# A change to a kernel

A Trainium2 kernel in raw Bass. Each change is traced through the code before it is run; then its result is given, and at the end why.

## The inputs

From the reference program:

~~~python
D_MODEL = 1024
BATCH = 1
SEQ = 256
DEPTH = 1
LRU_WIDTH = 1024
LRU_BLOCKS = 16
LRU_BLOCK_W = LRU_WIDTH // LRU_BLOCKS
CONV_WIDTH = 4
LRU_C = 8.0
HEAD_DIM = 64
N_Q_HEADS = 16
N_KV_HEADS = 4
Q_PER_KV = N_Q_HEADS // N_KV_HEADS
ATTN_WIDTH = N_Q_HEADS * HEAD_DIM
KV_WIDTH = N_KV_HEADS * HEAD_DIM
WINDOW = 128
BLOCK = 128
ROPE_THETA = 10000.0
D_FF = 2816
MACARON_SCALE = 0.5
NORM_EPS = 1e-6
MASK_VALUE = -1e30
IN_WIDTH = 2 * LRU_WIDTH + ATTN_WIDTH + 2 * KV_WIDTH + 2 * D_MODEL
IN_SPLITS = (
    LRU_WIDTH,
    2 * LRU_WIDTH,
    2 * LRU_WIDTH + ATTN_WIDTH,
    2 * LRU_WIDTH + ATTN_WIDTH + KV_WIDTH,
    2 * LRU_WIDTH + ATTN_WIDTH + 2 * KV_WIDTH,
    2 * LRU_WIDTH + ATTN_WIDTH + 2 * KV_WIDTH + D_MODEL,
)
DEPTH_2 = 2
CONV_WIDTH_2 = 512
CONV_GROUPS = 8
CONV_K = 3
MLA_HEADS = 8
MLA_Q_LORA = 256
MLA_KV_LORA = 128
MLA_NOPE = 64
MLA_ROPE = 32
MLA_V = 64
MLA_QK = MLA_NOPE + MLA_ROPE
DIL_PATTERNS = ((128, 1), (512, 4), (2048, 16))
DIL_HEADS = 8
def setup_inputs(seed=0):
    out = dict(first_inputs(seed))
    for name, value in second_inputs(seed + 1).items():
        if name != "x":
            out[name + "_2"] = value
    return out
def setup_inputs(seed=0):
    import zlib
    import numpy as np
    out = dict(_drawn_inputs(seed))
    spreads = {}
    factors = {'lru_b_a': 8.0,
     'lru_b_x': 8.0,
     'attn_sinks': 2.697,
     'ffn2_post_g': 3.133,
     'norm_g_2': 4.304,
     'b_gate_2': 4.319,
     'conv_b_2': 25.754,
     'q_a_norm_g_2': 8.0,
     'kv_a_norm_g_2': 8.0,
     'mla_q_norm_g_2': 8.0,
     'mla_k_norm_g_2': 8.0,
     'dil_q_norm_g_2': 30.447,
     'dil_k_norm_g_2': 30.14}
    for name, (base, spread) in spreads.items():
        noise = np.random.default_rng([zlib.crc32(name.encode()), seed]).standard_normal(out[name].shape)
        drawn = base * np.exp(spread * noise) if base else spread * noise
        out[name] = jnp.asarray(drawn.astype(out[name].dtype))
    for name, factor in factors.items():
        out[name] = (out[name] * factor).astype(out[name].dtype)
    return out
~~~

## The kernel

This version passes the check below. Parts that the changes do not touch are left out, as marked.

~~~python
import math
from contextlib import ExitStack
import concourse.bass as bass
import numpy as np
from concourse import mybir
F32 = mybir.dt.float32
F32R = mybir.dt.float32r
ALU = mybir.AluOpType
ACT = mybir.ActivationFunctionType
AX = mybir.AxisListType
P = 128
SEQ = 256
TOK = SEQ // P
D = 1024
KD = D // P
D_FF = 2816
FF_STEP = 256
FF_STEPS = D_FF // FF_STEP
# ... lines 19 to 24 left out
HEAD = 64
# ... lines 26 to 36 left out
DILATIONS = (1, 4, 16)
DIL_BACK = 128
CONV2 = 3
W2 = 512
# ... lines 41 to 46 stand in the diff
FFN1_AT = 0
MIX_AT = FFN1_AT + FFN_TILES
FFN2_AT = MIX_AT + MIX_TILES
LAYER_AT = FFN2_AT + FFN_TILES
# ... lines 51 to 55 left out
def slot_windows():
    wins = [(s, 0, ALL_TILES, 0) for s in range(BASE_SLOTS)]
    wins += [(4, 0, MIX_AT + 32, 0), (5, 0, MIX_AT + 32, 0), (6, 0, MIX_AT + 32, 0), (7, MIX_AT, MIX_AT + 32, MIX_AT),
             (6, MIX_AT + 56, layer_at(0) + 51, MIX_AT + 52), (7, MIX_AT + 56, FFN2_AT + 4, MIX_AT + 52),
# ... lines 60 to 62 left out
        at, after = layer_at(layer), layer_at(layer + 1)
# ... lines 64 to 95 left out
def At(base, layer=0, per=0):
    return base + layer * per
class Steps:
    def __init__(self, eng, sem):
        self.eng, self.sem, self.n = eng, sem, 0
    def mark(self, ins):
        ins.then_inc(self.sem, 1)
        self.n += 1
    def sync(self):
        self.eng.wait_ge(self.sem, self.n)
    def link(self, ins):
        self.mark(ins)
        self.sync()
# ... lines 109 to 123 left out
def block_program(nc, x, weights, consts, params1, gains, lru_w, layer_params, gate_bias, selectors, out):
    ctx = ExitStack()
    with ctx:
        def sb(name, shape, dt=F32):
            return ctx.enter_context(nc.sbuf_tensor(name, shape, dt))
        def sem(name):
            return ctx.enter_context(nc.semaphore(name))
# ... lines 131 to 139 left out
        res = sb("res", [P, TOK, D])
        norm = sb("norm", [P, TOK, D])
# ... lines 142 to 149 left out
        probs = sb("probs", [P, 1024])
# ... lines 151 to 161 left out
        def view(at, *shape):
            n = int(np.prod(shape))
            assert at + n <= ARENA, (at, shape)
            flat = arena[:, at:at + n]
# ... lines 166 to 183 left out
        xc = view(12064, KD, SEQ)
        lru_a = view(14112, KD, SEQ)
        lru_i = view(16160, KD, SEQ)
        lru_e = view(18208, KD, SEQ)
# ... lines 188 to 190 left out
        gelu = norm[:, :, :].rearrange("p t (f s) -> p (t f) s", s=SEQ)
# ... lines 192 to 203 left out
        ga_t = view(11520, 3, TOK, D)
# ... lines 205 to 211 left out
        merged2 = view(17664, TOK, D)
        merge_tmp2 = view(17664 + 2048, TOK, 512)
        ff_b = view(11008, TOK, FF_STEP)
        pre_rows = [view(2304, D), view(3328, D), view(2304, D), view(5888, D), view(9472, D)]
# ... lines 216 to 221 left out
        psum = ctx.enter_context(nc.psum_tensor("psum", [P, 8, 512], F32))
# ... lines 223 to 232 left out
        def wide(b, n):
            return psum[:, b:8, :].rearrange("p b n -> p (b n)")[:, 0:n]
# ... lines 235 to 240 left out
        weights_used = sem("weights_used")
# ... lines 242 to 253 left out
        dve_step = sem("dve_step")
# ... lines 255 to 257 left out
        first_rows_done = sem("first_rows_done")
# ... lines 259 to 261 left out
        post_squares = sem("post_squares")
# ... lines 263 to 287 left out
        q_copied_b = sem("q_copied_b")
        sink_done = sem("sink_done")
        half_swish = sem("half_swish")
        ri_ready = sem("ri_ready")
# ... lines 292 to 302 stand in the diff
        lru_hi = sem("lru_hi")
        lru_lo = sem("lru_lo")
        heads_ready = sem("heads_ready")
        heads_turned = sem("heads_turned")
# ... lines 307 to 337 left out
        (F_KV, F_Q0, F_Q1, F_XB0, F_XB1, F_GATE0, F_GATE1, F_R0, F_I0, F_GL0, F_R1, F_I1, F_GL1, F_GA0,
# ... lines 339 to 341 left out
        def freed(fill, layer=None):
            fills = FILLS1 if layer is None else FILLS2
            who = fills[fill]
            n = fills[:fill + 1].count(who)
            if layer is None:
                return FREED[who], n
            return FREED[who], At(FILLS1.count(who) + n, layer, FILLS2.count(who))
# ... lines 349 to 366 left out
        def _(pool):
# ... lines 368 to 370 left out
            def inverse_root(at, n, width, done, factor=1.0):
                nonlocal jobs
                jobs = jobs + 1
                pool.tensor_scalar(mean[:, 0:n], squares[:, at:at + n],
                                   1.0 / (width * factor ** 2), EPS / factor ** 2,
                                   ALU.mult, ALU.add).then_inc(mean_ready, 1)
                pool.wait_ge(mean_ready, jobs)
                pool.tensor_tensor(rstd[:, at:at + n], mean[:, 0:n], power[:, 0:n], ALU.pow).then_inc(done, 1)
            def pre_root(n, tok):
                pool.wait_ge(squares_ready, TOK * n + tok + 1)
                inverse_root(tok, 1, D, rstd_ready)
                pool.wait_ge(rstd_ready, TOK * n + tok + 1)
            def post_root(n, tok):
# ... lines 384 to 413 stand in the diff
            for l in range(LAYERS):
                if l:
                    for tok in range(TOK):
# ... lines 417 to 434 left out
        def _(act):
            step = Steps(act, act_step)
            next_tile = 0
            def split_hi(t):
                if FREE_AT[t]:
                    act.wait_ge(weights_used, FREE_AT[t])
                act.wait_ge(raw_loaded[t % RAW], 16 * (t // RAW + 1))
                act.activation(slot(t)[0], raw[:, t % RAW, :], ACT.Copy).then_inc(hi_ready, 1)
            def refill(done, most=2):
                nonlocal next_tile
# ... lines 445 to 448 left out
            def pre_square(n, tok):
# ... lines 450 to 453 left out
                act.activation(norm[:, tok, :], res[:, tok, :], ACT.Square,
                               accum_out=squares[:, tok:tok + 1]).then_inc(squares_ready, 1)
            def post_square(n, tok, last):
                if tok == 0:
# ... lines 458 to 464 stand in the diff
                    act.wait_ge(norm_turned, 4 * n + 2 * tok + b + 1)
                    act.activation(x_hi[:, 4 * b:4 * b + 4, tok * P:(tok + 1) * P],
                                   psum[:, 4 + 2 * tok + b, :].rearrange("p (k s) -> p k s", s=P), ACT.Copy
# ... lines 468 to 470 left out
            def bank_copies(dst, f0, src, scale, done):
                for b in range(2):
                    act.activation(dst[:, f0 + 2 * b:f0 + 2 * b + 2, :].rearrange("p f s -> p (f s)"),
                                   src[:, 512 * b:512 * (b + 1)], ACT.Copy, scale=scale).then_inc(done, 1)
# ... lines 475 to 478 left out
            def swish(f, i, tok, base):
                if tok == 0:
                    act.wait_ge(gate_done, FF_STEPS * f + i + 1)
                else:
                    act.wait_ge(weights_used, gate_tile(base, i) + 4)
# ... lines 484 to 486 left out
                act.activation(ff_t[:, tok, :], psum[:, gate_bank(i, tok), 0:FF_STEP], ACT.Tanh, scale=0.5
                               ).then_inc(swish_tanh, 1)
            def hidden_copy(f, i, toks):
                act.wait_ge(hidden_turned, hidden_count(f, i, toks))
                cols = slice(toks[0] * P, (toks[-1] + 1) * P)
# ... lines 492 to 494 left out
            def block1_scales():
                act.wait_ge(small_loaded, 32)
                act.activation(sel_r[:, :], sel_stage, ACT.Copy)
                step.link(act.activation(soft[:, 0, :], par[:, B_LAM:B_LAM + KD], ACT.Abs))
                act.activation(soft[:, 1, :], soft[:, 0, :], ACT.Exp, scale=-1.0).then_inc(abs_exp, 1)
            def ffn(f, base):
# ... lines 501 to 544 left out
                post_square(2 * f, 0, base + FFN_TILES)
# ... lines 546 to 554 left out
                post_square(2 * f, 1, base + FFN_TILES)
# ... lines 556 to 559 left out
            def exps(u, rows):
                act.wait_ge(max_ready, u)
                for n, (lo, hi, col) in enumerate(rows):
                    ins = act.activation(probs[:, lo:hi], probs[:, lo:hi], ACT.Exp,
# ... lines 564 to 568 left out
            def chunk_done(at):
                act.wait_ge(weights_used, at)
# ... lines 571 to 574 left out
            act.activation(scores_max[:, 0:1], power[:, 0:1], ACT.Tanh)
# ... lines 576 to 597 left out
            def sink_part(u):
                qt, heads = UNITS1[u]
                cols = slice(qt * Q_HEADS + min(heads), qt * Q_HEADS + min(heads) + len(heads))
                act.activation(sink_exp[:, cols], sum_recip[:, cols], ACT.Exp).then_inc(sink_done, 1)
            act.wait_ge(fold_ready, 2)
            def lru_half(half):
                fs = slice(4 * half, 4 * half + 4)
                act.wait_ge(lru_ready, half + 1)
                act.activation(y1_hi[:, fs, :], gelu[:, fs, :], ACT.Copy, scale=0.5).then_inc(lru_hi, 1)
            def tanh_part(half, which):
                act.wait_ge(ri_ready, 2 * half + which + 1)
                fill = (F_R0, F_I0, F_R1, F_I1)[2 * half + which]
                dst = lru_i if which else lru_a
                for j in range(4):
                    f = 4 * half + j
                    ins = act.activation(dst[:, f, :], pair(fill)[:, j // 2, (j % 2) * SEQ:(j % 2 + 1) * SEQ],
                                         ACT.Tanh, scale=0.5, bias=half_bias[:, which * KD + f:which * KD + f + 1])
                ins.then_inc(act_freed, 1)
            for c in range(2, MIX_CHUNKS - 2):
                t = At(MIX_AT + 4 * c)
                u = c - 6
                if c == 5:
                    act.wait_ge(qk_turned, 1)
                    act.activation(q_t[:, 0:4, :].rearrange("p a s -> p (a s)"), wide(4, 1024), ACT.Copy,
                                   scale=HEAD ** -0.5).then_inc(q_copied, 1)
# ... lines 623 to 625 left out
                if c == 10:
                    act.wait_ge(sqrt_arg, 1)
                    flat = lru_e.rearrange("p f s -> p (f s)")
                    act.activation(flat, flat, ACT.Sqrt, scale=0.25).then_inc(sqrt_done, 1)
                if c == 9:
                    act.wait_ge(tl_ready, 1)
                    for f in range(KD):
                        ins = act.activation(lru_a[:, f, :], lru_a[:, f, :], ACT.Exp, scale=c4[:, f:f + 1],
# ... lines 634 to 645 left out
                if c in (6, 7):
                    h = c - 6
                    act.activation(gelu[:, 4 * h:4 * h + 4, :],
                                   pair(F_GATE0 + h).rearrange("p b (f s) -> p (b f) s", s=SEQ), ACT.Copy
                                   ).then_inc(act_freed, 1)
# ... lines 651 to 656 stand in the diff
                                   pair((F_GL0, F_GL1, F_GA0, F_GA1)[j]), ACT.Tanh, scale=0.5).then_inc(act_freed, 1)
                if c == 5:
                    act.wait_ge(qk_turned, 2)
                    act.activation(k_t.rearrange("p a s -> p (a s)"), psum[:, 4, :], ACT.Copy).then_inc(k_copied, 1)
# ... lines 661 to 666 left out
                if c == 14:
                    act.wait_ge(merged_turned, 1)
                    bank_copies(x_hi, 0, wide(4, 1024), 0.5, merged_hi)
                if 0 <= u < len(UNITS1):
                    exps(At(u + 1), rows1[u])
# ... lines 672 to 685 stand in the diff
                if c == 8:
                    for f in range(KD):
                        ins = act.activation(lru_tl[:, f, :], lru_a[:, f, :], ACT.Tanh, scale=c4[:, f:f + 1],
                                             bias=c4[:, f:f + 1])
# ... lines 690 to 692 left out
                if c == 12:
                    for half in range(2):
                        act.wait_ge(heads_turned, half + 1)
                        bank_copies(y2_hi, 4 * half, wide(4 + 2 * half, 1024), 1.0, heads_hi)
# ... lines 697 to 703 left out
            post_square(1, 0, FFN2_AT)
# ... lines 705 to 712 left out
            post_square(1, 1, FFN2_AT)
            refill(FFN2_AT)
            pre_square(2, 1)
            refill(FFN2_AT)
            ffn(1, FFN2_AT)
            step.restart()
            for l in range(LAYERS):
# ... lines 720 to 735 left out
                def dil_chunk(j):
                    z = norm[:, (j + 1) % 2, :].rearrange("p (t n) -> p t n", t=TOK)
# ... lines 738 to 744 left out
                    act.wait_ge(*freed(fill_of(1 + j), l))
                    act.activation(probs[:, :].rearrange("p (t n) -> p t n", t=TOK), z, ACT.Square
                                   ).then_inc(dil_squares, 1)
                def dil_copy(j):
# ... lines 749 to 751 left out
                    act.activation(dst[:, 4 * g:4 * g + 4, :].rearrange("p f s -> p (f s)"), wide(4, 1024), ACT.Copy,
                                   scale=gain).then_inc(dil_copied, 1)
                for c in range(1, LAYER_CHUNKS + 2):
# ... lines 755 to 775 left out
                    if c == 1:
                        z = norm[:, 0, :].rearrange("p (t n) -> p t n", t=TOK)
                        for n, (lo, hi) in enumerate(((0, 256), (256, 384))):
                            for tok in range(TOK):
                                ins = act.activation(z[:, tok, lo:hi], pair(0)[:, tok, lo:hi], ACT.Square,
# ... lines 781 to 792 left out
                    if c in (11, 12):
                        z = norm[:, c - 11, :].rearrange("p (t n) -> p t n", t=TOK)
                        act.activation(z, pair(fill_of(c - 1)), ACT.Tanh, scale=0.5).then_inc(silu_tanh, 1)
# ... lines 796 to 799 left out
                    if c == 16:
                        act.activation(a_z, pair(fill_of(c - 1)).rearrange("p b (f s) -> p (b f) s", s=SEQ), ACT.Tanh,
                                       scale=0.5).then_inc(silu_tanh, 1)
                    if 17 <= c <= 22:
                        i = c - 17
                        act.activation(ga_t[:, i // 2, :, (i % 2) * 512:(i % 2 + 1) * 512], pair(fill_of(c - 1)),
                                       ACT.Tanh, scale=0.5).then_inc(act_freed, 1)
# ... lines 807 to 809 left out
                    if c == 2:
                        act.wait_ge(lora_turned, At(1, l, 1))
                        for k in range(3):
                            gain = lp[:, L_QA + k:L_QA + k + 1]
                            act.activation(y2_hi[:, 4 + k, :], wide(4, 1024)[:, k * SEQ:(k + 1) * SEQ], ACT.Copy,
                                           scale=gain).then_inc(lora_hi, 1)
                    if c == 4:
                        act.activation(qk_sq, qk, ACT.Square).then_inc(mla_squares, 1)
# ... lines 818 to 820 left out
                    if c == 8:
                        for r in range(2):
                            act.wait_ge(mla_turned, At(r + 1, l, 4))
                            act.activation(mla_t[0:QK, 4 * r:4 * r + 4, :].rearrange("p h s -> p (h s)"),
                                           wide((6, 4)[r % 2], 1024)[0:QK, :], ACT.Copy).then_inc(mla_copied, 1)
# ... lines 826 to 828 left out
                    if c == 8:
                        for r in range(2, 4):
                            act.wait_ge(mla_turned, At(r + 1, l, 4))
                            act.activation(mla_t[0:QK, 4 * r:4 * r + 4, :].rearrange("p h s -> p (h s)"),
                                           wide((6, 4)[r % 2], 1024)[0:QK, :], ACT.Copy).then_inc(mla_copied, 1)
                    if c == 2:
# ... lines 835 to 840 left out
                        for tok in range(TOK):
                            act.activation(qk[:, tok, 0:MLA_HEADS, :].rearrange("p h n -> p (h n)"),
                                           wide(2 * ((3 + tok) % 2), MLA_HEADS * QK), ACT.Copy).then_inc(act_freed, 1)
                        refill(t + 6)
                    if c == 14:
                        act.wait_ge(heads_turned, At(3, l, 2))
                        bank_copies(y1_hi, 4, wide(4, 1024), 0.5, heads_hi)
                    if c == 17:
                        act.wait_ge(ya_ready, At(1, l, 1))
                        act.activation(y1_hi[:, 0:4, :], a_z, ACT.Copy, scale=0.5).then_inc(ya_hi, 1)
# ... lines 851 to 855 left out
                bank_copies(y2_hi, 0, wide(4, 1024), 0.5, heads_hi)
# ... lines 857 to 860 left out
                bank_copies(x_hi, 0, wide(4, 1024), 0.5, merged_hi)
# ... lines 862 to 879 left out
        def _(dve):
# ... lines 881 to 886 left out
            def refill(done, most=2):
                nonlocal next_tile
# ... lines 889 to 892 left out
            def rest(out_, in_, scale, hi):
                return dve.scalar_tensor_tensor(out_, in_, scale, hi.bitcast(F32), ALU.mult, ALU.subtract)
            def bank_rests(lo, hi, f0, src, scale, copied, n, done):
                for b in range(2):
                    fs = slice(f0 + 2 * b, f0 + 2 * b + 2)
# ... lines 898 to 906 stand in the diff
                dve.scalar_tensor_tensor(res[:, tok, :], norm[:, tok, :], rstd[:, 2 + tok:3 + tok],
                                         res[:, tok, :], ALU.mult, ALU.add).then_inc(x_ready, 1)
            def pre_scale(n, tok):
                dve.wait_ge(pre_loaded[n], 16)
                dve.wait_ge(rstd_ready, TOK * n + tok + 1)
                dve.scalar_tensor_tensor(norm[:, tok, :], res[:, tok, :], rstd[:, tok:tok + 1], pre_rows[n],
                                         ALU.mult, ALU.mult).then_inc(pre_scaled, 1)
            def x_rest(n, tok):
                for b in range(2):
                    part = (slice(None), slice(4 * b, 4 * b + 4), slice(tok * P, (tok + 1) * P))
# ... lines 917 to 919 left out
            def swiglu(f, i, toks):
                ff = (ff_a, ff_b)[i % 2]
                n = TOK * (FF_STEPS * f + i)
                for tok in toks:
                    dve.wait_ge(swish_tanh, n + tok + 1)
                    dve.scalar_tensor_tensor(ff[:, tok, :], ff_t[:, tok, :], 1.0, psum[:, gate_bank(i, tok), 0:FF_STEP],
                                             ALU.add, ALU.mult).then_inc(half_swish, 1)
# ... lines 927 to 931 left out
            def hidden_rest(f, i, toks):
                dve.wait_ge(hidden_hi, hidden_count(f, i, toks))
                cols = slice(toks[0] * P, (toks[-1] + 1) * P)
# ... lines 935 to 938 left out
            def ffn(f, base):
# ... lines 940 to 976 left out
                g = gate_tile(base, i)
                refill(g)
                swiglu(f, i, (0,))
# ... lines 980 to 986 stand in the diff
                refill(g + 4)
                hidden_rest(f, i, (1,))
                refill(g + 5)
                pre_scale(2 * f + 1, 0)
# ... lines 991 to 997 stand in the diff
                refill(g + 8)
                pre_scale(2 * f + 1, 1)
            def rows(n, width):
                return probs[:, 0:n * width].rearrange("p (h s) -> p h s", h=n)
            def mask_scores(u, qt, n, mask):
                width = P * (qt + 1)
                dve.wait_ge(scores_ready, u)
                step.link(dve.tensor_tensor(rows(n, width), wide(4, n * width).rearrange("p (h s) -> p h s", h=n),
                                            mask[:, SEQ - width:].unsqueeze(1).broadcast_to([P, n, width]), ALU.add))
# ... lines 1007 to 1012 left out
            def recip_sums(lo, hi):
                step.link(dve.reciprocal(sum_recip[:, lo:hi], scores_sum[:, lo:hi]))
# ... lines 1015 to 1019 left out
            def rotate(first, second, cos, sin, temps):
# ... lines 1021 to 1023 left out
                for dst, a, b in ((0, first, cos), (1, second, sin), (2, second, cos), (3, first, sin)):
                    step.mark(dve.tensor_tensor(tmp[dst], a, b, ALU.mult))
                step.sync()
                step.mark(dve.tensor_tensor(first, tmp[0], tmp[1], ALU.subtract))
                step.mark(dve.tensor_tensor(second, tmp[2], tmp[3], ALU.add))
                step.sync()
            e, two_e, t_, t2, poly = (soft[:, j, :] for j in range(1, 6))
            def block1_constants(part):
                if part == 0:
# ... lines 1033 to 1035 left out
                    step.link(dve.tensor_scalar(two_e, e, 2.0, None, ALU.add))
                    step.link(dve.reciprocal(two_e, two_e))
                    step.link(dve.tensor_tensor(t_, e, two_e, ALU.mult))
                    step.link(dve.tensor_tensor(t2, t_, t_, ALU.mult))
                    step.link(dve.tensor_scalar(poly, t2, 1.0 / 17.0, 1.0 / 15.0, ALU.mult, ALU.add))
                for odd in (13, 11, 9, 7) if part == 0 else (5, 3, 1):
                    step.link(dve.tensor_tensor(poly, poly, t2, ALU.mult))
                    step.link(dve.tensor_scalar(poly, poly, 1.0 / odd, None, ALU.add))
                if part == 1:
                    step.link(dve.tensor_tensor(poly, poly, t_, ALU.mult))
                    step.link(dve.tensor_scalar(t_, par[:, B_LAM:B_LAM + KD], -1.0, 0.0, ALU.mult, ALU.max))
                    step.link(dve.scalar_tensor_tensor(t_, poly, 2.0, t_, ALU.mult, ALU.add))
# ... lines 1048 to 1061 left out
            temps = [probs[:, 0:512], probs[:, 512:], probs_t[:, 0:512], probs_t[:, 512:]]
# ... lines 1063 to 1066 left out
            def conv1(half, taps):
                dve.wait_ge(*freed(F_XB0 + half))
                fs = range(4 * half, 4 * half + 4)
                w = par[:, B_CONVW:B_CONVW + CONV1 * KD]
                for tap in taps:
                    if tap:
                        step.sync()
                    for f in fs:
                        if tap == 0:
                            ins = dve.tensor_scalar(xc[:, f, :], xb[:, f, 0:SEQ], w[:, f:f + 1],
                                                    par[:, B_CONVB + f:B_CONVB + f + 1], ALU.mult, ALU.add)
                        else:
                            ins = dve.scalar_tensor_tensor(xc[:, f, :], xb[:, f, tap:tap + SEQ],
                                                           w[:, tap * KD + f:tap * KD + f + 1], xc[:, f, :],
                                                           ALU.mult, ALU.add)
                        if tap < CONV1 - 1:
                            step.mark(ins)
                if tap == CONV1 - 1:
                    ins.then_inc(conv_done, 1)
            def recip_part(qt):
                part = slice(qt * Q_HEADS, (qt + 1) * Q_HEADS)
                dve.wait_ge(sink_done, (2, 6)[qt])
                step.link(dve.tensor_tensor(scores_sum[:, part], scores_sum[:, part], sink_exp[:, part], ALU.add))
                recip_sums(qt * Q_HEADS, (qt + 1) * Q_HEADS)
            def flat(v):
# ... lines 1092 to 1097 stand in the diff
                    step.mark(dve.tensor_tensor_scan(xc[:, f, :], lru_a[:, f, :], lru_i[:, f, :], 0.0,
# ... lines 1099 to 1104 stand in the diff
                dve.wait_ge(lru_ready, half + 1)
                rest(y1_lo[:, fs, :], gelu[:, fs, :], 0.5, y1_hi[:, fs, :]).then_inc(lru_lo, 1)
            def gated(dst, gate, fill):
                return dve.scalar_tensor_tensor(dst, gate, 1.0, pair(fill), ALU.add, ALU.mult)
            step.link(dve.memset(xb[:, :, 0:CONV1 - 1], 0.0))
            dve.wait_ge(*freed(F_KV))
# ... lines 1111 to 1115 left out
            def add_product1(h):
                part = slice(h * 512, (h + 1) * 512)
                dve.wait_ge(weights_used, MIX_AT + 4 * (14 + h))
                gated(merge_tmp1, gate_t[:, 1, :, part], F_PA0 + h).then_inc(dve_freed, 1)
                dve.wait_ge(*freed(F_PA0 + h))
                dve.tensor_tensor(merged1[:, :, part], merged1[:, :, part], merge_tmp1, ALU.add
                                  ).then_inc(merged_ready, 1)
            for c in range(2, MIX_CHUNKS - 2):
# ... lines 1124 to 1127 left out
                if c == 10:
                    dve.tensor_scalar(flat(lru_e), flat(lru_e), -1.0, 0.0, ALU.mult, ALU.max).then_inc(sqrt_arg, 1)
                if c == 5:
                    dve.wait_ge(qk_turned, 1)
                    dve.tensor_scalar(flat(q_t[:, 4:8, :]), wide(6, 1024), HEAD ** -0.5, None, ALU.mult
# ... lines 1133 to 1136 left out
                if 0 <= u < len(UNITS1):
# ... lines 1138 to 1140 left out
                    step.link(negated_max(n, P * (qt + 1)))
# ... lines 1142 to 1145 left out
                    step.link(dve.scalar_tensor_tensor(top, sink, -1.0, top, ALU.mult, ALU.min))
                    dve.tensor_tensor(over, sink, top, ALU.add).then_inc(max_ready, 1)
                if c == 14:
                    add_product1(0)
# ... lines 1150 to 1155 stand in the diff
                if c == 4:
                    rotate_q(1)
                    dve.sem_inc(rope_ready, 1)
                if c in (5, 6):
# ... lines 1160 to 1168 stand in the diff
                    dve.wait_ge(values_ready, 6)
                    recip_part(1)
                    divide_rows(heads1[1], wide(6, 1024), Q_HEADS, Q_HEADS).then_inc(values_read, 1)
                if c in (5, 6):
                    conv1(c - 5, range(2, CONV1))
                if c == 9:
                    dve.wait_ge(decay_squared, 1)
                    step.link(dve.scalar_tensor_tensor(flat(lru_e), flat(lru_e), 1.0, flat(lru_tl), ALU.add, ALU.mult))
# ... lines 1177 to 1182 stand in the diff
                    divide_rows(heads1[0], wide(6, 1024), Q_HEADS, 0).then_inc(values_read, 1)
                if c in (12, 13):
                    h = c - 12
                    dve.wait_ge(weights_used, (t + (2 - 2 * h)))
                    gated(merged1[:, :, h * 512:(h + 1) * 512], gate_t[:, 0, :, h * 512:(h + 1) * 512], F_PL0 + h
                          ).then_inc(dve_freed, 1)
                if c == 12:
                    for half in range(2):
                        bank_rests(y2_lo, y2_hi, 4 * half, wide(4 + 2 * half, 1024), 1.0, heads_hi, At(2 * half),
                                   heads_lo)
            t = MIX_AT + 4 * (MIX_CHUNKS - 2)
            add_product1(1)
# ... lines 1195 to 1201 stand in the diff
            pre_scale(2, 0)
            refill(t + 4)
            refill(t + 5)
# ... lines 1205 to 1211 stand in the diff
            pre_scale(2, 1)
            ffn(1, FFN2_AT)
            step.restart()
            for l in range(LAYERS):
                base = At(LAYER_AT, l, LAYER_TILES)
                dve.wait_ge(layer_loaded, At(16, l, 16))
                step.mark(dve.tensor_scalar(lp[:, L_DQ:L_DQ + 3], lp[:, L_DQ:L_DQ + 3], HEAD ** -0.5, None, ALU.mult))
                step.mark(dve.tensor_scalar(lp[:, L_GQ:L_GQ + QK], lp[:, L_GQ:L_GQ + QK], QK ** -0.5, None, ALU.mult))
# ... lines 1220 to 1226 left out
                def z_of(n):
                    return norm[:, n, :].rearrange("p (t n) -> p t n", t=TOK)
                def dil_sum(j):
                    dve.wait_ge(dil_squares, At(j + 1, l, 6))
                    at = 8 + 16 * (j % 2)
                    dve.tensor_reduce(squares[:, at:at + 16], probs[:, :].rearrange("p (h n) -> p h n", n=HEAD), AX.X,
                                      ALU.add).then_inc(dil_sums, 1)
                def dil_norm(j):
                    at = 8 + 16 * (j % 2)
                    dve.wait_ge(dil_rstd, At(j + 1, l, 6))
                    dve.wait_ge(*freed(fill_of(1 + j), l))
                    z = norm[:, (j + 1) % 2, :].rearrange("p (h n) -> p h n", n=HEAD)
# ... lines 1239 to 1242 left out
                def conv2(taps):
                    for tap in taps:
                        for f in range(4):
                            w = L_CONVW + 4 * tap + f
                            if tap == 0:
                                ins = dve.tensor_scalar(a_y[:, f, :], conv_in[:, f, 0:SEQ], lp[:, w:w + 1],
                                                        lp[:, L_CONVB + f:L_CONVB + f + 1], ALU.mult, ALU.add)
                            else:
                                ins = dve.scalar_tensor_tensor(a_y[:, f, :], conv_in[:, f, tap:tap + SEQ],
                                                               lp[:, w:w + 1], a_y[:, f, :], ALU.mult, ALU.add)
                            step.mark(ins)
# ... lines 1254 to 1260 left out
                def add_product(m, h):
                    part = slice(h * 512, (h + 1) * 512)
# ... lines 1263 to 1267 left out
                    dve.wait_ge(*freed(fill, l))
                    ins = dve.tensor_tensor(merged2[:, :, part], merged2[:, :, part], merge_tmp2, ALU.add)
                    if m == 2:
                        ins.then_inc(merged_ready, 1)
                    else:
                        step.link(ins)
                UB = len(UNITS1)
                for c in range(1, LAYER_CHUNKS + 2):
# ... lines 1276 to 1281 left out
                    if 0 <= u:
# ... lines 1283 to 1287 left out
                        else:
# ... lines 1289 to 1291 left out
                            for n, (h, g) in enumerate((h, g) for h in heads for g in range(DIL_GROUPS)):
                                step.mark(dve.scalar_tensor_tensor(
                                    probs[:, n * width:(n + 1) * width], dil_dist[:, g, SEQ - width:], -slope(g, h),
                                    wide(4, 1024)[:, n * width:(n + 1) * width], ALU.mult, ALU.add))
# ... lines 1296 to 1300 left out
                    if c == 14:
                        dve.wait_ge(weights_used, t)
                        dve.wait_ge(*freed(fill_of(12), l))
                        step.link(dve.tensor_tensor(conv_in[:, :, CONV2 - 1:], a_c,
# ... lines 1305 to 1307 left out
                    if c == 15:
                        conv2((2,))
                        dve.wait_ge(weights_used, t)
# ... lines 1311 to 1324 left out
                    if c == 1:
# ... lines 1326 to 1330 left out
                        dve.wait_ge(*freed(0, l))
# ... lines 1332 to 1363 left out
                    if c in (22, 23):
                        dve.wait_ge(weights_used, (t + 2))
# ... lines 1366 to 1377 left out
                    if c == 4:
                        dve.tensor_reduce(squares[:, 56:72], qk_sq[:, 1, :, :], AX.X, ALU.add).then_inc(mla_sums, 1)
# ... lines 1380 to 1417 left out
                dve.wait_ge(weights_used, t + 2)
# ... lines 1419 to 1422 left out
                dve.wait_ge(weights_used, t + 4)
# ... lines 1424 to 1428 left out
                for tok in range(TOK):
                    if tok == 0:
                        dve.wait_ge(first_rows_done, 4 + l)
                    else:
                        dve.wait_ge(weights_used, t + 12)
# ... lines 1434 to 1444 left out
        def _(pe):
# ... lines 1446 to 1459 left out
            def dense(t, xs, ks, width, out_of, first, last):
# ... lines 1461 to 1463 left out
                ins.then_inc(weights_used, 1)
            def one_half(t, tok, xs, ks, width, out_of, first, last):
# ... lines 1466 to 1468 left out
                if tok:
                    ins.then_inc(weights_used, 1)
                return ins
            def dense_features(t, q, out_):
# ... lines 1473 to 1480 left out
                ins.then_inc(weights_used, 1)
# ... lines 1482 to 1499 left out
            def down(f, i, tok, j):
                last = i == FF_STEPS - 1
                if j == 0:
                    pe.wait_ge(hidden_lo, hidden_count(f, i, (tok,) if last else (0, 1)))
# ... lines 1504 to 1507 left out
                if last and tok == 0 and j == 1:
                    ins.then_inc(first_rows_done, 1)
# ... lines 1510 to 1589 left out
            def fill_ready(fill, l=None):
                if fill >= 2:
                    pe.wait_ge(*freed(fill - 2, l))
# ... lines 1593 to 1629 left out
            def out_products(t, turn_second, n, following):
# ... lines 1631 to 1644 left out
                ins.then_inc(first_rows_done, 1)
# ... lines 1646 to 1740 left out
            for l in range(LAYERS):
# ... lines 1742 to 1805 left out
                for c in range(2, LAYER_CHUNKS):
# ... lines 1807 to 1858 left out
                    if c == 2:
                        pe.wait_ge(*freed(1, l))
                        for tok in range(TOK):
                            if tok:
                                pe.wait_ge(*freed(2, l))
                            for k in range(2):
# ... lines 1865 to 1870 left out
                                if tok:
                                    ins.then_inc(weights_used, 1)
# ... lines 1873 to 1983 left out
    for at, half in ((C_ROPE1, HALF), (C_ROPE2, ROPE2 // 2)):
# ... lines 1985 to 2036 left out
~~~

## The check

Each version is built for the chip and then run in the instruction-level simulator with its race detector on. The run must end, and the outputs must be finite and agree with the reference within bounds. A version can fail by a data race, a semaphore race, a deadlock, NaN or inf, wrong values, a read of memory that it has not written, or a refusal by the build. The simulator fills memory that was never written with NaN and refuses most reads of bytes that still belong to an earlier tile. The race detector takes semaphore waits and drains, with what follows from them, as order. Queue order serves between TensorE's matmuls and transposes, except in the row-tile case below; on another engine it does not order a compute instruction's write after an earlier compute instruction's read, whatever the distance. It also counts as data races, when nothing orders them, two engines on one PSUM bank and 32-partition quadrant, reads included; two matmuls from different row tiles of one tiling mode into one bank and quadrant; and two Pool instructions in which different Q7 cores both read or both write the same 16 partitions, the cores being counted from each operand's start partition. A wait on an engine's compute instruction covers its earlier compute instructions. Most reads of SBUF or PSUM bytes last written under another tensor's name are refused, padding included.

## Change 1, to the kernel above

~~~diff
--- before.py
+++ after.py
@@ -41,6 +41,7 @@
 K2 = W2 // P
 EPS = 1e-6
 GELU_C = math.sqrt(2.0 / math.pi)
+GELU_A = 0.044715
 FFN_TILES = 6 * FF_STEPS
 MIX_CHUNKS = 17
 MIX_TILES = 4 * MIX_CHUNKS
@@ -292,11 +293,10 @@
         tl_ready = sem("tl_ready")
         decay_ready = sem("decay_ready")
         decay_squared = sem("decay_squared")
+        gelu_squared = sem("gelu_squared")
         gelu_arg = sem("gelu_arg")
         gelu_tanh = sem("gelu_tanh")
         gelu_ready = sem("gelu_ready")
-        input_ready = sem("input_ready")
-        pool_step = sem("pool_step")
         sqrt_arg = sem("sqrt_arg")
         sqrt_done = sem("sqrt_done")
         lru_ready = sem("lru_ready")
@@ -384,30 +384,9 @@
                 pool.wait_ge(post_squares, TOK * n + tok + 1)
                 inverse_root(2 + tok, 1, D, post_rstd, (0.5, 1.0, 0.5)[n])
                 pool.wait_ge(post_rstd, TOK * n + tok + 1)
-            def rg_lru():
-                def flat(v):
-                    return v.rearrange("p f s -> p (f s)")
-                def link(ins):
-                    nonlocal steps
-                    steps += 1
-                    ins.then_inc(pool_step, 1)
-                    pool.wait_ge(pool_step, steps)
-                steps = 0
-                pool.wait_ge(*freed(F_GATE1))
-                link(pool.tensor_tensor(flat(lru_e), flat(gelu), flat(gelu), ALU.mult))
-                link(pool.tensor_scalar(flat(lru_e), flat(lru_e), GELU_C * 0.044715, GELU_C, ALU.mult, ALU.add))
-                pool.tensor_tensor(flat(lru_e), flat(lru_e), flat(gelu), ALU.mult).then_inc(gelu_arg, 1)
-                pool.wait_ge(*freed(F_I1))
-                link(pool.tensor_scalar(flat(lru_i), flat(lru_i), 1.0, None, ALU.add))
-                pool.tensor_tensor(flat(lru_i), flat(lru_i), flat(xc), ALU.mult).then_inc(input_ready, 1)
-                pool.wait_ge(gelu_tanh, 1)
-                link(pool.tensor_scalar(flat(lru_e), flat(lru_e), 1.0, None, ALU.add))
-                pool.tensor_tensor(flat(gelu), flat(gelu), flat(lru_e), ALU.mult).then_inc(gelu_ready, 1)
             for tok in range(TOK):
                 pre_root(0, tok)
             for n in range(3):
-                if n == 1:
-                    rg_lru()
                 for tok in range(TOK):
                     post_root(n, tok)
                     pre_root(n + 1, tok)
@@ -458,7 +437,7 @@
                     act.wait_ge(first_rows_done, n + 1)
                 else:
                     act.wait_ge(weights_used, last)
-                act.activation(norm[:, tok, :], wide(4 + 2 * tok, D), ACT.Square,
+                act.activation(probs[:, :], wide(4 + 2 * tok, D), ACT.Square,
                                accum_out=squares[:, 2 + tok:3 + tok]).then_inc(post_squares, 1)
             def x_copy(n, tok):
                 for b in range(2):
@@ -651,6 +630,9 @@
                 if c == 7:
                     tanh_part(0, 0)
                     tanh_part(0, 1)
+                    act.wait_ge(*freed(F_GATE1))
+                    act.activation(lru_e.rearrange("p f s -> p (f s)"), gelu.rearrange("p f s -> p (f s)"), ACT.Square
+                                   ).then_inc(gelu_squared, 1)
                 if 8 <= c <= 11:
                     j = c - 8
                     act.activation(gate_t[:, j // 2, :, (j % 2) * 512:(j % 2 + 1) * 512],
@@ -672,14 +654,14 @@
                     sink_part(u)
                 if c == 9:
                     act.wait_ge(decay_ready, 1)
-                    act.wait_ge(gelu_ready, 1)
+                    act.wait_ge(gelu_ready, 2)
                     act.activation(lru_e.rearrange("p f s -> p (f s)"), lru_a.rearrange("p f s -> p (f s)"),
                                    ACT.Square).then_inc(decay_squared, 1)
                 refill(t + 2)
                 if c == 8:
-                    act.wait_ge(gelu_arg, 1)
+                    act.wait_ge(gelu_arg, 2)
                     act.activation(lru_e.rearrange("p f s -> p (f s)"), lru_e.rearrange("p f s -> p (f s)"),
-                                   ACT.Tanh).then_inc(gelu_tanh, 1)
+                                   ACT.Tanh, scale=GELU_C * GELU_A).then_inc(gelu_tanh, 1)
                 if c == 10:
                     lru_half(0)
                 refill(t + 3)
@@ -898,9 +880,12 @@
                     dve.wait_ge(copied, (n + (b + 1)))
                     rest(lo[:, fs, :].rearrange("p f s -> p (f s)"), src[:, 512 * b:512 * (b + 1)], scale,
                          hi[:, fs, :].rearrange("p f s -> p (f s)")).then_inc(done, 1)
-            def post_scale(n, tok):
+            def post_scale(n, tok, last):
                 dve.wait_ge(gain_loaded, 16 * (n + 1))
-                dve.wait_ge(post_squares, TOK * n + tok + 1)
+                if tok == 0:
+                    dve.wait_ge(first_rows_done, n + 1)
+                else:
+                    dve.wait_ge(weights_used, last)
                 step.link(dve.tensor_tensor(norm[:, tok, :], wide(4 + 2 * tok, D), gain_row, ALU.mult))
             def post_add(n, tok):
                 dve.wait_ge(post_rstd, TOK * n + tok + 1)
@@ -980,7 +965,7 @@
                 hidden_rest(f, i, (0,))
                 refill(g + 1)
                 refill(g + 2)
-                post_scale(2 * f, 0)
+                post_scale(2 * f, 0, base + FFN_TILES)
                 refill(g + 3)
                 post_add(2 * f, 0)
                 swiglu(f, i, (1,))
@@ -991,7 +976,7 @@
                 refill(g + 6)
                 x_rest(2 * f + 1, 0)
                 refill(g + 7)
-                post_scale(2 * f, 1)
+                post_scale(2 * f, 1, base + FFN_TILES)
                 refill(g + 8)
                 post_add(2 * f, 1)
                 refill(g + 8)
@@ -1092,6 +1077,8 @@
                 return v.rearrange("p f s -> p (f s)")
             def lru(half):
                 fs = slice(4 * half, 4 * half + 4)
+                dve.wait_ge(gelu_ready, 2)
+                step.sync()
                 step.link(dve.tensor_tensor(flat(lru_i[:, fs, :]), flat(lru_i[:, fs, :]), flat(lru_e[:, fs, :]),
                                             ALU.mult))
                 for f in range(4 * half, 4 * half + 4):
@@ -1099,6 +1086,21 @@
                                                      ALU.mult, ALU.add))
                 step.sync()
                 dve.tensor_tensor(gelu[:, fs, :], gelu[:, fs, :], xc[:, fs, :], ALU.mult).then_inc(lru_ready, 1)
+            def gelu_input(half):
+                fs = slice(4 * half, 4 * half + 4)
+                dve.wait_ge(gelu_squared, 1)
+                dve.scalar_tensor_tensor(flat(lru_e[:, fs, :]), flat(lru_e[:, fs, :]), 1.0 / GELU_A,
+                                         flat(gelu[:, fs, :]), ALU.add, ALU.mult).then_inc(gelu_arg, 1)
+            def gelu_output(half):
+                fs = slice(4 * half, 4 * half + 4)
+                dve.wait_ge(gelu_tanh, 1)
+                dve.scalar_tensor_tensor(flat(gelu[:, fs, :]), flat(lru_e[:, fs, :]), 1.0, flat(gelu[:, fs, :]),
+                                         ALU.add, ALU.mult).then_inc(gelu_ready, 1)
+            def gate_input(half):
+                fs = slice(4 * half, 4 * half + 4)
+                dve.wait_ge(*freed((F_I0, F_I1)[half]))
+                step.mark(dve.scalar_tensor_tensor(flat(lru_i[:, fs, :]), flat(lru_i[:, fs, :]), 1.0,
+                                                   flat(xc[:, fs, :]), ALU.add, ALU.mult))
             def lru_rest(half):
                 fs = slice(4 * half, 4 * half + 4)
                 dve.wait_ge(lru_hi, half + 1)
@@ -1150,6 +1152,10 @@
                 if c == 3:
                     dve.wait_ge(*freed(F_Q1))
                     rotate_q(0)
+                if c == 8:
+                    gelu_input(0)
+                if c == 9:
+                    gelu_output(0)
                 refill(t + 1)
                 if c == 14:
                     bank_rests(x_lo, x_hi, 0, wide(4, 1024), 0.5, merged_hi, 0, merged_lo)
@@ -1160,9 +1166,12 @@
                     conv1(c - 5, range(2))
                 if c == 11:
                     lru_rest(1)
+                if c == 8:
+                    gelu_input(1)
+                if c == 9:
+                    gelu_output(1)
                 if c == 10:
                     dve.wait_ge(sqrt_done, 1)
-                    dve.wait_ge(input_ready, 1)
                     lru(0)
                 refill(t + 2)
                 if c == 12:
@@ -1177,6 +1186,8 @@
                 if c == 10:
                     lru_rest(0)
                 refill(t + 3)
+                if c in (8, 9):
+                    gate_input(c - 8)
                 if c == 8:
                     dve.wait_ge(values_ready, 2)
                     recip_part(0)
@@ -1195,7 +1206,7 @@
             refill(t)
             bank_rests(x_lo, x_hi, 4, second_half(F_PA0), 0.5, merged_hi, 2, merged_lo)
             refill(t + 1)
-            post_scale(1, 0)
+            post_scale(1, 0, FFN2_AT)
             refill(t + 2)
             post_add(1, 0)
             refill(t + 3)
@@ -1205,7 +1216,7 @@
             refill(t + 6)
             x_rest(2, 0)
             refill(t + 7)
-            post_scale(1, 1)
+            post_scale(1, 1, FFN2_AT)
             refill(FFN2_AT)
             post_add(1, 1)
             refill(FFN2_AT)
~~~

### Trace

1. Hunks in order.
- `GELU_A` is added as a constant.
- Semaphores: `gelu_squared` is added, `input_ready` and `pool_step` are dropped.
- Pool: `rg_lru` and its call go. It touched lru_e, lru_i, gelu and xc.
- ACT `post_square`: its discarded output moves from `norm[:, tok, :]` to `probs[:, :]`.
- ACT c == 7: a Square of gelu into lru_e.
- ACT c == 9 and c == 8: the waits become `gelu_ready, 2` and `gelu_arg, 2`, and the Tanh gets a scale.
- DVE `post_scale`: a parameter `last`; the wait on `post_squares` becomes `first_rows_done` or `weights_used`.
- DVE ffn: two calls carry `base + FFN_TILES`.
- DVE `lru`: a wait on `gelu_ready` and a `step.sync()`.
- DVE: new `gelu_input`, `gelu_output` and `gate_input`, called at c = 8 and 9; the `input_ready` wait goes.
- DVE after the mixer: two calls carry `FFN2_AT`.

2. GELU arithmetic. ACT writes lru_e = g². DVE forms (g² + 1/A)·g, and Tanh with scale C·A gives tanh(C(g + A·g³)). The removed Pool code built C·A·g² + C, times g. The two are equal. `gelu_output` gives (tanh + 1)·g, and the factor 0.5 remains in `lru_half`. The values hold.

3. GELU order. The ACT Square waits `freed(F_GATE1)`, and that increment belongs to the c in (6, 7) copies of gelu on ACT itself. `gelu_input` waits `gelu_squared` 1, and each half increments `gelu_arg` by 1, so the Tanh waits for 2. `gelu_output` waits `gelu_tanh` 1 and increments `gelu_ready` to 2 in all. The decay Square overwrites lru_e only behind `act.wait_ge(gelu_ready, 2)`. No access is loose along this chain.

4. Can the chain deadlock? In c = 8, DVE runs `gelu_input(0)`, `refill(t + 1)`, `gelu_input(1)`, `refill(t + 2)`. ACT waits `gelu_arg` 2 after its `refill(t + 2)`. What these DVE lines need before it is the c == 7 Square and ACT's refills up to t + 1, all earlier on ACT. In c = 9, ACT's wait for `gelu_ready` 2 stands before its `refill(t + 2)`, and DVE's `gelu_output(1)` stands before DVE's. The Tanh that DVE needs was issued in ACT's c = 8. No cycle shows in these lines.

5. Gate input. `gate_input(0)` waits `freed(F_I0)`, the increment on the last instruction of `tanh_part(0, 1)`; that covers the four lru_i features, as ACT is FIFO. xc comes from DVE's own `conv1`, whose last tap increments `conv_done` and not `dve_step`. Is the read of xc ordered? The gate matmuls take their input from xc, and their fills precede `ri_ready` and the tanh that `gate_input` waits for, so a route is likely; the PE lines are left out. The result is marked, and `lru` opens with `step.sync()`, which closes the read of lru_i. The same sync comes after `gate_input(1)` in c = 9.

6. The waits that left with `rg_lru`. `input_ready` ordered Pool's product before `lru(0)`; the product is now on DVE and covered by the sync. Pool's order around `post_root(1, ·)` loses only its own accesses to these buffers. The new wait for `gelu_ready` in `lru` names DVE's own increments and covers the final product's read of gelu.

7. `post_square` writes probs. Shape [128, 1024] against wide(·, D) with D = 1024: it fits. The readers of probs during attention finished before `post_square(1, 0)`, through transposes and values that lead to the projected rows. The two squares of a pair both write probs from ACT, ordered through ACT's `x_ready` wait in the `pre_square` between them, and nothing reads the result. Before block 1's rotations use probs as temporaries, `pre_square(1, tok)` on ACT feeds Pool and then DVE's `pre_scale`, which covers both squares. This hunk is acceptable as printed.

8. `post_scale` no longer waits for the square. Question: what now orders ACT's read of wide(4 + 2·tok, D) against DVE's read of the same view? For tok 0, n = 0: ACT does `act.wait_ge(first_rows_done, n + 1)`, then reads psum banks 4 and 5, all 128 partitions. DVE does `dve.wait_ge(first_rows_done, n + 1)`, then `dve.tensor_tensor(norm[:, tok, :], wide(4 + 2 * tok, D), gain_row, ALU.mult)`, which reads the same banks 4 and 5. Both start from one PE increment with value 1. `gain_loaded` is a DMA wait and gives no order to ACT.

9. Could another wait order them? `hidden_rest(f, i, (0,))` before it waits on ACT's `hidden_copy`. That copy must precede `post_square(2f, 0)`, since `first_rows_done` needs the last down product, which needs `hidden_lo`. It covers nothing later. DVE's refills wait on ACT's splits; whether one issued after the tok 0 square is among them is hidden in the left-out ffn lines.

10. The tok 1 pair of n = 1 is clearer. ACT prints `post_square(1, 1, FFN2_AT)` and then `refill(FFN2_AT)`. DVE prints `refill(t + 7)`, `post_scale(1, 1, FFN2_AT)`, `refill(FFN2_AT)`. Both wait `weights_used` at FFN2_AT and read banks 6 and 7. The matching refill is after the read on both sides. `x_rest(2, 0)` before it rests on the tok 0 copies. In the other direction, ACT's square waits only for PE's increment, and PE's tile does not need post_scale. Nothing printed orders the two reads.

11. Does read against read count? The Trainium skill's page on PSUM (Partial Sum Buffer) says that a ScalarE read together with a VectorE read in one bank and quadrant raises `PSUM_COLLISION`, with wrong data for the readers. The check also counts reads. The removed line `dve.wait_ge(post_squares, TOK * n + tok + 1)` was what kept ACT's read ahead of DVE's. `post_add` waits `post_rstd`, which follows the square, but that is after the colliding read.

12. Weighing. Values, GELU chain and slots hold, and no deadlock shows. The fault is the unordered ACT and DVE reads of PSUM banks 4 to 7 in the post-norm, probably met first at the end of the first FFN. The two engines are released by the same event, so the overlap does not depend on an unlucky schedule. The forecast is a data race through a PSUM bank conflict.

Verdict before the run: it fails with a data race (chance of passing: 4 in 100).

### Result

The version failed with a data race.

~~~text
PsumBankConflict: PSUM bank conflict (core 0): Activation READ(psum) and the earlier DVE READ(psum) both use PSUM bank 4, partitions 0-31, and nothing orders them: the earlier instruction is DVE instruction #152 and engine Activation is only synchronized with DVE instructions through #150.
Prior Instruction I-3456 : DVE TensorTensor wait:S[first_rows_done]>=1 out=[dt.float32@norm_set:[[2048, 128], [1, 1024]]] in=[dt.float32@psum_set+2048:[[4096, 128], [1, 1024]], dt.float32@arena_set+1024:[[21760, 128], [1, 1024]]] op=AluOpType.mult  update:S[dve_step]++1
Current Instruction I-1378 : ACT Activation wait:S[first_rows_done]>=1 out=[dt.float32@probs_set:[[1024, 128], [1, 1024]], dt.float32@squares_set+2:[[80, 128], [1, 1]]] in=[dt.float32@psum_set+2048:[[4096, 128], [1, 1024]], 0, 1, 0] func=ActivationFunctionType.Square  update:S[post_squares]++1
~~~

## Trying a fix

Steps 8 and 11 found this fault. The Activation read, I-1378, is `post_square`'s Square; the DVE read, I-3456, instruction #152, is `post_scale`'s multiply. Both wait `first_rows_done` for 1 and read bank 4, while Activation is synchronized with DVE only through #150. The repair must restore the `post_squares` wait in `post_scale`, which serves both tokens and all three norms.

~~~diff
--- before.py
+++ after.py
@@ -887,4 +887,5 @@
                 else:
                     dve.wait_ge(weights_used, last)
+                dve.wait_ge(post_squares, TOK * n + tok + 1)
                 step.link(dve.tensor_tensor(norm[:, tok, :], wide(4 + 2 * tok, D), gain_row, ALU.mult))
             def post_add(n, tok):
~~~

Each DVE read of banks 4 to 7 in `post_scale` now follows ACT's Square of the same token. The counts run from 1 to 6, as before the change, and the Square itself waits only for PE; what ACT needs from DVE ahead of it likely stands before `post_scale` in DVE's order, so a new cycle is not likely. The wait also puts later DVE writes to `probs` behind the discarded squares. What remains is a fault the first one hid, in the new GELU chain or in `gate_input`'s read of `xc`, whose PE route is left out. Chance of passing: 88 in 100.

The patched version passed the check.

The run confirms that the `post_squares` wait clears the reported conflict and that no other fault shows in the checker; the patched version was not run on a chip. The patch cures the fault. It gives up the change's release of `post_scale` from the square, but keeps the `probs` output. The two PE waits above the new line are now redundant. Restoring this wait is one repair and not the only possible one, since either order of the two reads would do. `post_square` waiting for DVE's multiply, through a semaphore, would give the other order; that was not tried, and whether it closes a cycle with the refills rests on left-out lines.

## Why change 1 failed

The deciding rule comes from the check, which counts two engines on one PSUM bank and quadrant, reads included; the Trainium skill's PSUM page agrees. That page measured ScalarE read against VectorE read raising an error with wrong data, so a chip is exposed whenever the two reads meet in one bank and quadrant at the same time (this kernel: not run there). Before the change, DVE's wait for ACT's square protected these reads.

The trace in hindsight. The forecast was right, by the right cause. Step 8 decided it, and step 11 correctly identified the removed wait.

Step 12 is false in "the overlap does not depend on an unlucky schedule": the common event only sets the earliest start. Overlap in time still needs both engines to have reached their waits, and DVE has `gain_loaded` besides; what is certain is the missing order.

Step 9 left open whether a hidden refill orders the pair; the message settles that none does. Step 5 (xc, PE lines left out) and step 7 (attention's readers of probs) rested on unprinted code. The pass settles both for the checker, since the patched version keeps `gate_input` and the square's write to probs. The tok 1 pair of step 10 is likely the same fault, not run separately; the restored wait covers it too.

To carry over. When a consumer's wait on another engine is replaced by a wait on the common producer, check whether both engines then read the same PSUM bank and quadrant. Two reads also need an order between them there.
